# A change to a kernel

A Trainium2 kernel in Tile. Each change is traced through the code before it is run; then its result is given, and at the end why.

## The inputs

From the reference program:

~~~python
D_MODEL = 1024
BATCH = 1
SEQ = 1024
DEPTH = 2
DEC_BATCH = 1
DEC_SEQ = 32
PAST_LEN = 128
CHUNK = 64
N_A = DEPTH // 2
N_B = DEPTH - N_A
D_MIX = D_MODEL
CONV_W = 3
N_HEADS = 16
HEAD_DIM = D_MODEL // N_HEADS
D_ATT = N_HEADS * HEAD_DIM
D_FF = 2816
Q_BLOCK = 128
EPS = 1e-6
kernel_name = "yoco_shortconv_fox_convffn_step"
_drawn_inputs = setup_inputs
def setup_inputs(seed: int = 0) -> dict:
    key = jax.random.key(seed)
    ks = jax.random.split(key, 24)
    f32 = jnp.float32
    nrm = lambda k, shape, s: jax.random.normal(k, shape, f32) * s
    gain = lambda k, shape: 1.0 + 0.01 * jax.random.normal(k, shape, f32)
    w_kv = nrm(ks[9], (D_MODEL, 2 * D_ATT + N_HEADS), D_MODEL ** -0.5)
    w_kv = w_kv.at[:, 2 * D_ATT:].multiply(0.1)
    return {
        "x_prompt": nrm(ks[0], (BATCH, SEQ, D_MODEL), 1.0),
        "x_sample": nrm(ks[1], (DEC_BATCH, DEC_SEQ, D_MODEL), 1.0),
        "state_conv_a": nrm(ks[2], (N_A, DEC_BATCH, CONV_W - 1, D_MIX), 1.0),
        "state_ffn_conv": nrm(ks[3], (DEPTH, DEC_BATCH, CONV_W - 1, 2 * D_FF), 1.0),
        "cache_k": nrm(ks[4], (DEC_BATCH, PAST_LEN, N_HEADS, HEAD_DIM), 1.0),
        "cache_v": nrm(ks[5], (DEC_BATCH, PAST_LEN, N_HEADS, HEAD_DIM), 1.0),
        "cache_logf": jax.nn.log_sigmoid(4.0 + 0.1 * jax.random.normal(ks[6], (DEC_BATCH, PAST_LEN, N_HEADS), f32)),
        "a_norm": gain(ks[7], (N_A, D_MODEL)),
        "w_a_in": nrm(ks[8], (N_A, D_MODEL, 3 * D_MIX), D_MODEL ** -0.5),
        "a_conv_w": nrm(ks[10], (N_A, CONV_W, D_MIX), CONV_W ** -0.5),
        "w_a_out": nrm(ks[11], (N_A, D_MIX, D_MODEL), D_MIX ** -0.5),
        "kv_norm": gain(ks[12], (D_MODEL,)),
        "w_kv": w_kv,
        "b_f": 4.0 + 0.1 * jax.random.normal(ks[13], (N_HEADS,), f32),
        "b_norm": gain(ks[14], (N_B, D_MODEL)),
        "w_q": nrm(ks[15], (N_B, D_MODEL, D_ATT), D_MODEL ** -0.5),
        "w_o": nrm(ks[16], (N_B, D_ATT, D_MODEL), D_ATT ** -0.5),
        "ffn_norm": gain(ks[17], (DEPTH, D_MODEL)),
        "w_ffn_up": nrm(ks[18], (DEPTH, D_MODEL, 2 * D_FF), D_MODEL ** -0.5),
        "ffn_conv_w": nrm(ks[19], (DEPTH, CONV_W, 2 * D_FF), CONV_W ** -0.5),
        "w_ffn_down": nrm(ks[20], (DEPTH, D_FF, D_MODEL), D_FF ** -0.5),
        "final_norm": gain(ks[21], (D_MODEL,)),
    }
def setup_inputs(seed=0):
    import zlib
    import numpy as np
    out = dict(_drawn_inputs(seed))
    spreads = {}
    factors = {'cache_logf': 200.0,
     'a_norm': 3.829,
     'kv_norm': 157.76,
     'b_norm': 200.0,
     'ffn_norm': 26.765,
     'final_norm': 163.425,
     'cache_k': 29.063,
     'cache_v': 37.474}
    for name, (base, spread) in spreads.items():
        noise = np.random.default_rng([zlib.crc32(name.encode()), seed]).standard_normal(out[name].shape)
        drawn = base * np.exp(spread * noise) if base else spread * noise
        out[name] = __import__('jax').numpy.asarray(drawn.astype(out[name].dtype))
    for name, factor in factors.items():
        out[name] = (out[name] * factor).astype(out[name].dtype)
    return out
~~~

## The kernel

This version passes the check below. Parts that the changes do not touch are left out, as marked.

~~~python
from contextlib import ExitStack, contextmanager
from itertools import zip_longest
import numpy as np
import concourse.bass as bass
import concourse.bacc as bacc
import concourse.tile as tile
from concourse import mybir
from concourse.bass_utils import run_bass_kernel_spmd
from concourse.masks import make_identity
F32 = mybir.dt.float32
BF = mybir.dt.bfloat16
F32R = mybir.dt.float32r
AF = mybir.ActivationFunctionType
OP = mybir.AluOpType
D = 1024
SEQ = 1024
DEC = 32
PAST = 128
HEADS = 16
HD = 64
DFF = 2816
EPS = 1e-6
TT = SEQ + DEC
S0 = SEQ
PAD = 2
TC = TT + PAD
CA = ((0, 384), (384, 768), (768, TT))
LO, HI = slice(0, 64), slice(64, 128)
HALF = ((LO, HI), (HI, LO))
CH = ((0, 352), (352, 704), (704, TT))
HALVES = ((0, TT // 2), (TT // 2, TT))
HB = TT // 2
QB = HB // 2
SIDE = TT // 12
WID = TT + 2 * PAD
ENDS = tuple((i, i + TT // 4) for i in range(0, TT, TT // 4))
NK = D // 128
NF = DFF // 128
NP = HEADS // 2
SLOTS = 20
UPSLOTS = 14
NEG = -3.0e38
ORDER = (0, 2, 1, 3)
BANKS = dict(d=(3, 512), s=(2, 1024), o=(1, 512))
UPBANKS = dict(d=(2, 512), p=(3, 1024))
WIDE = ''.join(t * n for t, (n, _) in BANKS.items())
AHEAD = 30
MATMULS = 6
def spread(c, before, less=0):
    cut = [(max(c[0], a), min(c[1], b), i) for i, (a, b) in enumerate(((0, SEQ), (SEQ, TT)), 1)]
    if not before:
        return [(slice(*c), slice(*c))]
    return [(slice(a, b), slice(a + i * before - less, b + i * before - less)) for a, b, i in cut if a < b]
class InOrder:
    def __init__(self, tc, engine):
        self.tc, self.engine = tc, engine
    def __getattr__(self, name):
        f = getattr(self.engine, name)
        return lambda *a, **k: self.tc.keep_in_program_order(f(*a, **k))
class Strict:
    def __init__(self, tc, nc):
        self.nc = nc
        self.tensor, self.vector, self.scalar = (InOrder(tc, e) for e in (nc.tensor, nc.vector, nc.scalar))
    def __getattr__(self, name):
        return getattr(self.nc, name)
class Net:
    def __init__(self, ctx, tc, a):
        self.tc, self.nc, self.a = tc, tc.nc, a
        self.xp = ctx.enter_context(tc.tile_pool(name="xp", bufs=3 * NK))
        self.wp = ctx.enter_context(tc.tile_pool(name="wp", bufs=4))
        self.cp = ctx.enter_context(tc.tile_pool(name="cp", bufs=1))
        self.sm = ctx.enter_context(tc.tile_pool(name="sm", bufs=2))
        self.dr = ctx.enter_context(tc.tile_pool(name="dr", bufs=1, space=bass.MemoryType.DRAM))
        self.wide = True
        self.turn = 0
        self.xd = [[self.dr.tile([128, HB], F32, name=f"xd{m}{i}") for i in range(2)] for m in range(NK)]
        self.last = []
# ... lines 78 to 80 left out
    def strict(self):
        nc, self.nc = self.nc, Strict(self.tc, self.nc)
        yield
        self.nc = nc
    def at(self, steps, fn):
        self.due.setdefault(self.step + steps, []).append(fn)
    def job(self, fn, cost=0.5, wait=0, label=None):
        self.jobs.append((self.step + wait, cost, fn, label))
    def until(self, label):
        while label and any(j[3] == label for j in self.jobs):
            self.jobs.pop(0)[2]()
    def tick(self, room=1.0):
        self.step += 1
        for fn in self.due.pop(self.step, ()):
            fn()
        while self.jobs and room > 0 and self.jobs[0][0] <= self.step:
            _, cost, fn, _ = self.jobs.pop(0)
            fn()
            room -= cost
    def finish(self):
        while self.due:
            self.tick(0)
        for _, _, fn, _ in self.jobs:
            fn()
        self.jobs = []
    def keep(self, name, shape=None, dt=F32):
        return self.xp.tile(shape or [128, TT], dt, name=name, tag="x")
    def slot(self, name, shape=None, dt=F32, tag="slot", bufs=None):
        return self.ph.tile(shape or [128, TT], dt, name=name, tag=tag, **({"bufs": bufs} if bufs else {}))
    def temp(self, name):
        return self.slot(name, None, F32, *self.temps)
    @contextmanager
    def phase(self, bufs, temps=("slot", None), banks=BANKS):
        self.temps, self.banks, self.rtag = temps, banks, ("slot", None) if temps[0] == "slot" else ("rs", 1)
        with (self.tc.tile_pool(name="ph", bufs=bufs) as self.ph,
              self.tc.tile_pool(name="ps", bufs=1, space=bass.MemoryType.PSUM) as self.ps):
            yield
    def spilled(self, m):
        return zip(self.xd[m], (slice(*c) for c in HALVES))
    def spill(self, x, m):
        for d, cs in self.spilled(m):
            self.nc.sync.dma_start(d, x[m][:, cs])
    def load(self, x, m):
        x[m] = self.keep(f"x{m}")
        for d, cs in self.spilled(m):
            self.nc.sync.dma_start(x[m][:, cs], d)
    def bank(self, tag):
        n, w = self.banks[tag]
        return self.ps.tile([128, w], F32, name="pb_" + tag, tag=tag, bufs=n)
    def dbank(self):
        if not self.wide or self.banks is UPBANKS:
            return self.bank("d")
        tag = WIDE[self.turn % len(WIDE)]
        self.turn += 1
        return self.bank(tag)
    def spare(self):
        return "o" if "o" in self.banks else "d"
    def singles(self, but=()):
        tags = [(t, w) for t, (n, w) in self.banks.items() if t not in but for _ in range(n)]
        while True:
            for tag, w in tags[-1:] + tags[:-1]:
                t = self.bank(tag)
                for i in range(0, w, 512):
                    yield t[:, i:i + 512]
    def const(self, name, src, shape):
        t = self.cp.tile(shape, F32, name=name)
        self.nc.sync.dma_start(t, src)
        return t
    def consts(self):
        nc, a = self.nc, self.a
        self.gain = self.const("gain", a["gains"], [128, 6, NK])
        self.kq = self.cp.tile([128, 2, NK], F32, name="kq")
        nc.vector.tensor_copy(self.kq[:, 0], self.gain[:, 2])
        nc.vector.tensor_scalar(self.kq[:, 1], self.gain[:, 3], HD ** -0.5, None, op0=OP.mult)
        self.ident = self.cp.tile([128, 128], F32, name="ident")
        make_identity(nc, self.ident)
        self.ones = self.cp.tile([128, 128], F32, name="ones")
        nc.vector.memset(self.ones, 1.0)
        self.epst = self.cp.tile([128, 1], F32, name="epst")
        nc.vector.memset(self.epst, EPS)
    def staged(self, src, raw=None):
        nc = self.nc
        raw = raw or self.wp.tile([128, NK, 128], F32, name="wraw", bufs=1)
        nc.sync.dma_start(raw, src.rearrange("p (k c) -> p k c", c=128))
        h, l = (self.wp.tile([128, NK, 128], F32R, name=n, tag="w") for n in ("wh", "wl"))
        self.ready.append((h, l))
        yield
        self.nc.scalar.activation(h, raw, AF.Copy)
        yield
        self.nc.vector.tensor_sub(l, raw, h.bitcast(F32))
        yield
    def weights(self, src, gain=None, keep=False, cuts=((0, 8),)):
        nc = self.nc
        raw = self.wp.tile([128, NK, 128], F32, name="wraw", bufs=1)
        src = src.rearrange("p (k c) -> p k c", c=128)
# ... lines 176 to 182 left out
        h, l = (self.keep(n, [128, NK, 128], F32R) if keep else self.wp.tile([128, NK, 128], F32R, name=n, tag="w")
# ... lines 184 to 188 left out
    def split(self, src, name, gain=None, keep=True, cuts=((slice(0, TT), slice(0, TT)),)):
        nc = self.nc
        h, l = ((self.keep if keep else self.slot)(name + i, dt=F32R) for i in "hl")
        for d, p in cuts:
            if gain is None:
                self.high = nc.scalar.activation(h[:, d], src[:, p], AF.Copy)
                nc.vector.tensor_sub(l[:, d], src[:, p], h[:, d].bitcast(F32))
            else:
                self.high = nc.scalar.activation(h[:, d], src[:, p], AF.Copy, scale=gain)
                nc.vector.scalar_tensor_tensor(l[:, d], src[:, p], gain, h[:, d].bitcast(F32),
                                               op0=OP.mult, op1=OP.subtract)
        return h, l
    def chain(self, ps, w, xs, c, ks=None):
        nc = self.nc
        n = len(xs)
        for i in ks or range(n):
            (xh, xl), (wh, wl) = xs[i], w[i]
            nc.tensor.matmul(ps, wh, xh[:, c[0]:c[1]], start=(i == 0), stop=False)
            nc.tensor.matmul(ps, wh, xl[:, c[0]:c[1]], start=False, stop=False)
            nc.tensor.matmul(ps, wl, xh[:, c[0]:c[1]], start=False, stop=(i == n - 1))
    def start(self, acc, fresh):
        self.acc, self.fresh, self.raws, self.rs = acc, fresh, [], None
    def outer(self, w, xs, cuts):
        ps = [self.dbank()[:, :c[1] - c[0]] for c in cuts]
        for k in range(NK):
            for t, c in zip(ps, cuts):
                self.chain(t, w, xs, c, range(k, k + 1))
        return ps
    def unit(self, src, xs, dst, before=0):
        nc = self.nc
        h, l = self.ready.pop(0) if self.ready else self.weights(src)
# ... lines 220 to 234 left out
    def settle(self):
        for r, c in self.rstd(self.acc):
            for t, before in self.raws:
                for p, d in spread(c, before):
                    self.nc.vector.tensor_mul(t[:, d], t[:, d], r[:, p.start - c[0]:p.stop - c[0]])
    def square_add(self, x, acc, m, hurry=False):
        nc = self.nc
        n = x.shape[-1]
        if m == 0:
            nc.scalar.activation(acc, x, AF.Square)
            return lambda: None
        sq = self.temp("sq")[:, :n]
        nc.scalar.activation(sq, x, AF.Square)
        return lambda: (nc.vector if hurry or m == NK - 1 else nc.gpsimd).tensor_add(acc, acc, sq)
    def rstd(self, acc, cuts=CH):
        out = self.rs = self.slot("rstd", None, F32, *self.rtag)
        for c in cuts:
            for _ in self.rstd_steps(acc, out, c):
                pass
            yield out[:, slice(*c)], c
    def rstd_steps(self, acc, out, c, own=False):
        nc = self.nc
        cs, n = slice(*c), (c[1] - c[0]) // SIDE
        def bank():
            return self.bank(self.spare()) if own else self.dbank()
        ps = bank()[:SIDE, :n]
        for i in range(n):
            a = c[0] + i * SIDE
            nc.tensor.matmul(ps[:, i:i + 1], acc[:, a:a + SIDE], self.ones[:, :1], start=True, stop=True)
        e, w, r = (self.sm.tile([SIDE, n], F32, name="n" + k, tag="n" + k, bufs=2) for k in "ewr")
        nc.scalar.activation(e, ps, AF.Sqrt, bias=self.epst[:SIDE], scale=1.0 / D)
        yield
        nc.vector.tensor_scalar(w, ps, -0.5 / D, -0.5 * EPS, op0=OP.mult, op1=OP.add)
        nc.vector.reciprocal(r, e)
        nc.vector.tensor_mul(e, r, r)
        nc.vector.tensor_mul(e, e, w)
        nc.vector.scalar_tensor_tensor(r, e, 1.5, r, op0=OP.add, op1=OP.mult)
        dg = self.diag([SIDE, n, SIDE])
        nc.vector.tensor_mul(dg, self.ident[:SIDE, None, :SIDE].to_broadcast([SIDE, n, SIDE]),
                             r[:, :, None].to_broadcast([SIDE, n, SIDE]))
        yield
        ps = bank()[:, :c[1] - c[0]]
        nc.tensor.matmul(ps, self.ones[:SIDE], dg.rearrange("p n c -> p (n c)"), start=True, stop=True)
        nc.scalar.activation(out[:, cs], ps, AF.Copy)
        yield
    def diag(self, shape):
        return self.temp("dg")[:SIDE, :shape[1] * SIDE].rearrange("p (n c) -> p n c", c=SIDE)
    def tokenwise(self, weight, acts, x, scale, units=(), lag=False):
        g, hurry = len(acts), not units
        banks, wide = self.singles(self.spare()), self.singles()
        acc, out = self.keep("acc"), self.keep("rstd")
        def add(ps, m, c, cs):
            self.nc.vector.tensor_add(x[m][:, cs], x[m][:, cs], ps)
            self.at(1, self.square_add(x[m][:, cs], acc[:, cs], m, hurry))
            if not hurry:
                i = c[0] // HB
                self.nc.sync.dma_start(self.xd[m][i][:, c[0] - i * HB:c[1] - i * HB], x[m][:, cs])
        self.b = {n: [None] * (NK // 2) for n in ("11", "12", "21", "22", "t1", "t2", "t3", "t4")}
        for c in ENDS:
            cs, n = slice(*c), c[1] - c[0]
            early = [next(wide)[:, :n] for _ in range(NK)] if lag and c is ENDS[0] else []
            for m, ps in enumerate(early):
                self.chain(ps, weight(m), acts, c, range(g - 1))
            if c is ENDS[-1]:
                for i, u in enumerate(units):
                    w = self.staged(u, self.keep("wr", [128, NK, 128]) if i else None)
                    next(w)
                    for k in range(2):
                        self.at(3 + 3 * i + k, lambda w=w: next(w))
                for m in range(2 if units else 0):
                    for k, f in enumerate(self.part(x, 0, m)):
                        self.at(NK - 2 + m + k, f)
            for m in range(NK):
                ps = early[m] if early else next(banks)[:, :n]
                self.chain(ps, weight(m), acts, c, range(g - 1, g) if early else None)
                self.tick()
                self.at(1, lambda ps=ps, m=m, c=c, cs=cs: add(ps, m, c, cs))
            steps = self.rstd_steps(acc, out, c, True)
            for k in range(3):
                self.at(3 + k, lambda f=steps: next(f))
            if c is ENDS[-1]:
                self.norm = scale(c, out[:, cs])
            else:
                for f in scale(c, out[:, cs]):
                    self.job(f, 0.45, 9 if c is ENDS[-2] and units else 7)
        for fn in self.due.pop(self.step + 1):
            fn()
        if hurry:
            self.finish()
            for f in self.norm:
                f()
    def part(self, x, i, m):
        n = "21"[m < NK // 2] + "12"[i]
        def high():
            src = x[m][:, slice(*HALVES[i])]
            t = self.b[n][m % (NK // 2)] = (self.slot if n == "12" else self.keep)("b", [128, 2, HB], F32R)
            self.nc.scalar.activation(t[:, 0], src, AF.Copy)
        def low():
            t = self.b[n][m % (NK // 2)]
            self.nc.vector.tensor_sub(t[:, 1], x[m][:, slice(*HALVES[i])], t[:, 0].bitcast(F32))
        return high, low
    def normalise(self, x, gain):
        def one(m, c, r):
            xc = x[m][:, slice(*c)]
            self.nc.vector.scalar_tensor_tensor(xc, xc, self.gain[:, gain, m:m + 1], r, op0=OP.mult, op1=OP.mult)
        def f(c, r):
            return [lambda m=m: one(m, c, r) for m in range(NK)]
        return f
    def result(self, x):
        per = 2
        def some(m, c, r):
            nc, cs, n = self.nc, slice(*c), c[1] - c[0]
            y = self.keep("y", [128, per, n])
            for i in range(per):
                gain = self.gain[:, 5, m + i:m + i + 1]
                if c is ENDS[-1] and m + per < NK:
                    nc.vector.scalar_tensor_tensor(y[:, i], x[m + i][:, cs], gain, r, op0=OP.mult, op1=OP.mult)
                else:
                    nc.scalar.activation(y[:, i], x[m + i][:, cs], AF.Copy, scale=gain)
                    nc.gpsimd.tensor_mul(y[:, i], y[:, i], r)
            nc.sync.dma_start(self.a["o_y"][m:m + per, :, cs].rearrange("m p c -> p m c"), y)
        def f(c, r):
            return [lambda m=m: some(m, c, r) for m in range(0, NK, per)]
        return f
    def resident(self, units):
        ws = [self.weights(u, keep=i > 1) for i, u in enumerate(units)]
        return lambda m: [tuple(t[:, m % 2 * 4 + k] for t in ws[m // 2]) for k in range(4)]
    def halo(self, u, st):
        v = bass.AP(tensor=u.tensor, offset=u.offset, ap=[u.ap[0], [SEQ + PAD, 2], [1, PAD]])
        self.nc.gpsimd.tensor_copy(v, st.rearrange("p (a b) -> p a b", b=2))
    def tail(self, dst, u):
        v = bass.AP(tensor=u.tensor, offset=u.offset + SEQ, ap=[u.ap[0], [PAD + DEC, 2], [1, PAD]])
        self.nc.gpsimd.tensor_copy(dst.rearrange("p (a b) -> p a b", b=2), v)
    def conv(self, u, w):
        y = self.tap(u, w)
        self.taps(y, u, w, 1)
        self.taps(y, u, w, 2)
        return y
    def tap(self, u, w):
        y = self.slot("y", [128, TC])
        self.nc.scalar.activation(y, u[:, 0:TC], AF.Copy, scale=w[:, 0:1])
        return y
    def taps(self, y, u, w, i):
        self.nc.vector.scalar_tensor_tensor(y, u[:, i:i + TC], w[:, i:i + 1], y, op0=OP.mult, op1=OP.add)
    def down(self, units, acts, x, done=None, lag=False):
        for _ in self.down_steps(units, acts, x, done, lag):
            pass
    def down_steps(self, units, acts, x, done=None, lag=False):
        nc, g = self.nc, len(acts)
        tiles, early = {}, {}
        banks = self.singles() if lag else iter(self.dbank, None)
        def wt(i):
            if i // 8 not in tiles:
                tiles[i // 8] = self.weights(units[i // 8])
            h, l = tiles[i // 8]
            return h[:, i % 8], l[:, i % 8]
        def some(m, c, ks=None):
            ps = early.setdefault((m, c), None)
            if ps is None:
                ps = early[m, c] = next(banks)[:, :c[1] - c[0]]
            self.chain(ps, [wt(m * g + k) for k in range(g)], acts, c, ks)
            return ps
        for m in range(2 if lag else 0):
            for c in CH:
                some(m, c, range(g - 1))
        for m in range(NK):
            for c in CH:
# ... lines 402 to 405 left out
                yield
    def normed(self, x, name, gain, first=False):
        acc = (self.slot if first else self.keep)("acc")
        parts = {}
        def f(m, c=(0, TT)):
            if self.late_square(x[m], acc, m, c):
                return
            parts[m] = self.split(x[m], name, None if gain is None else self.gain[:, gain, m:m + 1],
                                  cuts=[(slice(*c),) * 2 for c in (CH if first and m == 0 else ((0, TT),))])
            if c[0] == 0 or m < NK - 1:
                with self.tc.issue_after(self.high.ins):
                    self.square_add(x[m], acc, m)()
        return f, acc, parts
    def late_square(self, x, acc, m, c):
        if m == NK - 1 and c != (0, TT):
            self.square_add(x[:, c[0]:c[1]], acc[:, c[0]:c[1]], m)()
        return c[1] < TT
    def begin(self, x, early, late):
        k2, b = NK // 2, self.b
        us = [self.slot("u", [128, WID]) for _ in range(2)]
        one, two = (slice(*c) for c in HALVES)
        orders = tuple(range(NK)), tuple(k + i for k in range(k2) for i in (0, k2))
        def made(n, k, src, engine=None):
            def high():
                near = n in ("t2", "t4") or n == "t3" and k < 2
                t = b[n][k] = (self.keep if near else self.slot)("b", [128, 2, HB], F32R)
                self.nc.scalar.activation(t[:, 0], src, AF.Copy)
            def low():
                t = b[n][k]
                (engine or self.nc.vector).tensor_sub(t[:, 1], src, t[:, 0].bitcast(F32))
            return high, low
        def first(k):
            p, q = x[k], x[k + k2]
            self.nc.vector.tensor_sub(p[:, one], p[:, two], p[:, one])
            self.nc.gpsimd.tensor_sub(p[:, two], q[:, two], p[:, two])
        def second(k):
            q = x[k + k2]
            self.nc.vector.tensor_sub(q[:, two], q[:, two], x[k][:, one])
            self.nc.gpsimd.tensor_sub(q[:, one], q[:, two], q[:, one])
        t1 = [made("t1", k, x[k][:, one]) for k in range(k2)]
        t2 = [made("t2", k, x[k + k2][:, two]) for k in range(k2)]
        t3 = [made("t3", k, x[k][:, two]) for k in range(k2)]
        t4 = [made("t4", k, x[k + k2][:, one], self.nc.gpsimd) for k in range(k2)]
        for i in range(2):
            c = HALVES[i]
            ps = [self.bank("p").rearrange("p (q c) -> p q c", q=2) for _ in us]
            for n, m in enumerate(orders[i]):
                if i == 0:
                    for j in range(n + 2 if n == 0 else n + 3, min(n + 4, NK)):
                        for k, f in enumerate(self.part(x, 0, j)):
                            self.at(1 + k, f)
                    if n >= 6:
                        self.norms(x, orders[1][2 * n - 12:2 * n - 10])
                elif n < 2:
                    self.norms(x, orders[1][2 * n + 4:2 * n + 6])
                t = b["21"[m < k2] + "12"[i]][m % k2]
                for p, (h, l) in zip(ps, self.ready):
                    w = (h[:, m], l[:, m])
                    for q in range(2):
                        cq = slice(q * QB, (q + 1) * QB)
                        for z, (f, g) in enumerate(((0, 0), (0, 1), (1, 0))):
                            self.nc.tensor.matmul(p[:, q, :QB], w[f], t[:, g, cq], start=(n == 0 and z == 0),
                                                  stop=(n == NK - 1 and z == 2), skip_group_check=True)
                if i and n == 4 or not i and n == 0:
                    next(early)
                self.tick(0.4 if i == 0 or n < 2 else 0.7)
                if i and n % 2:
                    k = n // 2
                    self.job(lambda k=k: first(k), 0.7)
                    self.job(t1[k][0], 0)
                    if k:
                        self.job(t1[k - 1][1], 0.7)
            for u, p in zip(us, ps):
                if i == 0:
                    self.nc.scalar.activation(u[:, PAD:PAD + HB].rearrange("p (q c) -> p q c", q=2), p[:, :, :QB],
                                              AF.Copy)
                else:
                    for d, q, s in self.cuts():
                        self.nc.scalar.activation(u[:, d], p[:, q, s], AF.Copy)
        self.ready = []
        self.job(t1[-1][1], 0.7, label="t1")
        for k in range(k2 + 1):
            if k < k2:
                self.job(lambda k=k: second(k), 0.7)
                self.job(t2[k][0], 0)
            if k:
                self.job(t2[k - 1][1], 0.7, label="t2")
        order = (2, 3, 0, 1)
        for k, last in zip(order + (None,), (None,) + order):
            if k is not None:
                self.job(t3[k][0], 0)
            if last is not None:
                self.job(t3[last][1], 0.7, label="t3")
        todo = late(us)
        todo = iter([todo[i] for i in (0, 4, 1, 2, 3, 5, 6, 7)])
        for k in range(k2 + 1):
            if k < k2:
                self.job(t4[k][0], 0)
            if k:
                self.job(t4[k - 1][1], 0, label="t4")
                cost, f = next(todo)
                self.job(f, cost)
        for cost, f in todo:
            self.job(f, cost)
        return b, us
    def norms(self, x, ms):
        for m in ms:
            self.at(1, self.norm[m])
        for j, m in enumerate(ms):
            for k, f in enumerate(self.part(x, 1, m)):
                self.at(1 + j + k, f)
    def cuts(self):
        a, n = HB + PAD, SEQ - HB - QB
        return ((slice(a, a + QB), 0, slice(0, QB)), (slice(a + QB, a + QB + n), 1, slice(0, n)),
                (slice(WID - DEC, WID), 1, slice(n, QB)))
    def pipeline(self, n, group, make, down, done):
# ... lines 522 to 525 left out
        for gi, g in enumerate(groups):
            mine = []
            for j, i in enumerate(g):
                mine.append(make(i))
                if j == 0 and pend and not (gi == len(groups) - 1):
                    down(*pend, None)
                    pend = None
# ... lines 533 to 536 left out
    def convs(self, state, taps, n):
        t = self.slot("cv", [128, 11, n], F32, "cv", 1)
        st, cw, out = (t[:, i:j].rearrange("p i n -> p (i n)").rearrange("p (n i) -> p n i", n=n)
                       for i, j in ((0, 4), (4, 7), (7, 11)))
        self.nc.sync.dma_start(st, state)
        self.nc.sync.dma_start(cw, taps)
        return st, cw, out
    def mixer(self, x, parts, after):
# ... lines 545 to 547 left out
        def make(t):
# ... lines 549 to 559 left out
            for p, d in spread((0, TT), PAD, PAD):
                nc.vector.tensor_mul(y[:, d], y[:, d], gb[:, p])
            return self.split(y, "act", keep=False, cuts=spread((0, TT), PAD, PAD))
        def down(gi, acts, after):
            units = a["w_out"][4 * gi:4 * gi + 4]
            if after:
                ws = self.resident(units)
                with self.strict():
                    self.tokenwise(ws, acts, x, after, self.first(0))
            else:
                self.down(units, acts, x)
        self.pipeline(NK, 4, make, down, after)
        nc.sync.dma_start(a["o_conv_a"], out)
    def block(self, src, i):
        t = self.slot("wr", [128, NK // 2, 128], F32, "wr", 5)
        self.nc.sync.dma_start(t, src.rearrange("p (k c) -> p k c", c=128)[:, i * 4:i * 4 + 4])
        return t
    def operand(self, src, keep=False):
        nc, shape = self.nc, [128, 2, NK // 2, 128]
        t = self.keep("wk", shape, F32R) if keep else self.wp.tile(shape, F32R, name="wb", tag="w")
        nc.scalar.activation(t[:, 0], src, AF.Copy)
        nc.vector.tensor_sub(t[:, 1], src, t[:, 0].bitcast(F32))
        return t
    def product(self, ps, w, b, begin=True, end=True):
        nc = self.nc
        for q in range(2):
            cs = slice(q * QB, (q + 1) * QB)
            for k, t in enumerate(b):
                for n, (i, j) in enumerate(((0, 0), (0, 1), (1, 0))):
                    nc.tensor.matmul(ps[:, q, :QB], w[:, i, k], t[:, j, cs], start=(begin and k == 0 and n == 0),
                                     stop=(end and k == len(b) - 1 and n == 2), skip_group_check=True)
    def pair(self, top, low, b, us, near=False):
        u = (self.keep if near else self.slot)("u", [128, WID])
        v = self.slot("u", [128, WID])
        us += [u, v]
        mid = self.slot("mid", [128, HB], F32, "mid", 2)
        a11, a12, a21, a22 = self.block(top, 0), self.block(top, 1), self.block(low, 0), self.block(low, 1)
        s1, s2, s3 = (self.slot("ws", [128, NK // 2, 128], F32, "ws", 3) for _ in range(3))
        banks, ops = {}, {}
        def two(t):
            return t.rearrange("p (q c) -> p q c", q=2)
        m, c11, u3 = two(mid), two(u[:, PAD:PAD + HB]), two(v[:, PAD:PAD + HB])
        def operand(i, src, *sums):
            def add():
                for op, dst, x, y in sums:
                    getattr(self.nc.gpsimd, "tensor_" + op)(dst, x, y)
            def split(keep=False):
                ops[i] = self.operand(src, keep)
            return add, split
        def product(i, bank, n, begin=True):
            def f():
                if begin:
                    banks[bank] = two(self.bank("p"))
                self.product(banks[bank], ops[i], b[n], begin=begin)
            return f
        def got(bank):
            return banks[bank][:, :, :QB]
        return (
            (*operand(0, a11), product(0, "p", "11"), lambda: self.nc.scalar.activation(m, got("p"), AF.Copy)),
            (*operand(1, s2, ("add", s1, a21, a22), ("sub", s2, s1, a11)), product(1, "q", "t2"),
             lambda: self.nc.vector.tensor_add(m, m, got("q"))),
            (*operand(2, a12), product(2, "p", "21", False), lambda: self.nc.scalar.activation(c11, got("p"), AF.Copy)),
            (*operand(3, s3, ("sub", s3, a11, a21)), product(3, "q", "t3"),
             lambda: self.nc.vector.tensor_add(u3, m, got("q"))),
            (*operand(4, s1), product(4, "r", "t1"), lambda: self.late(v, u3, got("r"))),
            (*operand(5, a22), product(5, "q", "t4"), lambda: self.nc.vector.tensor_sub(u3, u3, got("q"))),
            (*operand(6, s2, ("sub", s2, a12, s2)), product(6, "r", "22", False), lambda: self.late(u, m, got("r"))),
        )
    def first_pair(self, top, low, b, us):
        todo = self.pair(top, low, b, us)
        later = todo[4][3]
        todo = [todo[i] for i in (0, 4, 2, 1, 3, 5, 6)]
        for i in (3, 4):
            todo[i][0]()
        yield
        for _, operand, _, _ in todo[:2]:
            operand(True)
        yield
        for i, (_, _, product, evict) in enumerate(todo):
            self.until({1: "t1", 3: "t2", 4: "t3", 5: "t4"}.get(i))
            product()
            self.tick(1.4)
            if i + 2 < len(todo):
                if i + 3 == len(todo):
                    todo[-1][0]()
                todo[i + 2][1]()
            if i != 1:
                evict()
            if i == 4:
                later()
            yield
    def late(self, dst, src, ps):
        for d, q, s in self.cuts():
            self.nc.vector.tensor_add(dst[:, d], src[:, q, s], ps[:, q, s])
    def first(self, l):
        return [self.a["w_up"][l, i] for i in (0, NF)]
    def ffn(self, l, x, done):
# ... lines 657 to 659 left out
        def act(t, g, v):
            y = {}
            def taps(i, u, t):
                self.halo(u, st[:, t])
                self.tail(out[:, t], u)
                y[i] = self.tap(u, cw[:, t])
            def last():
                self.nc.vector.tensor_mul(y[1], y[1], y[0])
                h = (self.slot if t % 2 else self.keep)("acth", dt=F32R)
                low = self.slot("actl", dt=F32R)
                for d, p in spread((0, TT), PAD, PAD):
                    self.nc.scalar.activation(h[:, d], y[1][:, p], AF.Copy)
                    self.nc.vector.tensor_sub(low[:, d], y[1][:, p], h[:, d].bitcast(F32))
                acts.append((h, low))
            todo = ((1.0, lambda: taps(0, g, t)),
                    (1.3, lambda: self.taps(y[0], g, cw[:, t], 1)),
                    (1.3, lambda: self.taps(y[0], g, cw[:, t], 2)),
                    (0.3, lambda: self.nc.scalar.activation(y[0], y[0], AF.Silu)),
                    (1.0, lambda: taps(1, v, NF + t)),
                    (1.3, lambda: self.taps(y[1], v, cw[:, NF + t], 1)),
                    (1.3, lambda: self.taps(y[1], v, cw[:, NF + t], 2)),
                    (2.5, last))
            return todo
        acts = []
        for t in range(1, NF):
            if t == 1:
                with self.strict():
                    early = self.first_pair(a["w_up"][l, 1], a["w_up"][l, NF + 1], self.b, later)
                    b, us = self.begin(x, early, lambda us: act(0, *us))
                    for _ in early:
                        pass
                self.finish()
                for _, f in act(1, *later):
                    f()
                fill, n, at, many, lag = iter(()), 0, 0, 4 * NK, 8
                continue
            if t % 2 == 0 and t < NF - 2:
                for _ in fill:
                    pass
                fill, acts, n, at = self.stream(a["w_down"][l, t - 2:t], acts), [], many, -lag
            us = []
            for todo in self.pair(a["w_up"][l, t], a["w_up"][l, NF + t], b, us, t == 2):
                for f in todo:
                    f()
                at += 1
                while n and (many - n) * (14 - lag) < at * many:
                    n -= 1
                    next(fill, None)
            for _, f in act(t, *us):
                f()
            if t % 2:
                lag = 2
        for m in range(NK):
            self.load(x, m)
# ... lines 714 to 716 left out
        else:
            ws = [self.operand(self.block(u, i), n % 2) for n, u in enumerate(units) for i in range(2)]
            with self.strict():
                self.tokenwise(lambda m: [(ws[m][:, 0, k], ws[m][:, 1, k]) for k in range(4)], acts, x,
                               self.result(x), lag=True)
        nc.sync.dma_start(a["o_conv_f"][l], out)
    def stream(self, units, acts):
# ... lines 724 to 738 left out
    def masks(self):
        nc = self.nc
        jp = self.keep("jp", [128, 128], mybir.dt.int32)
        nc.gpsimd.iota(jp, pattern=[[1, 128]], base=0, channel_multiplier=-1)
        self.mask = self.slot("mask", [128, SEQ], BF, "mask", 1)
        nc.vector.memset(self.mask, 0.0)
        nc.vector.tensor_scalar(self.mask[:, SEQ - 128:], jp, 0.0, NEG, op0=OP.is_gt, op1=OP.mult)
# ... lines 746 to 763 left out
        low = self.keep("zl", [H, TT])
# ... lines 765 to 825 left out
        for src, dst, old in ((ek, self.kb, self.cb), (eq, self.qb, None)):
# ... lines 827 to 841 left out
    def scratch(self):
        self.kb, self.qb, self.cb, self.oh, self.ol = (
            self.dr.tile(shape, F32, name=n) for n, shape in (
                ("kbd", [HEADS, 4, TT]), ("qbd", [HEADS, 4, TT]), ("cbd", [HEADS, 4, PAST]),
                ("ohd", [NP, 128, TT]), ("old", [NP, 128, TT])))
    def put(self, dst, src, low=None):
        nc = self.nc
        hi = dst.rearrange("p b (x c) -> p b x c", c=64)[:, :, 0:4:3]
        lo = dst.rearrange("p b (x c) -> p b x c", c=64)[:, :, 1:3]
        v = src.rearrange("p b (x c) -> p b x c", c=64)
        nc.scalar.activation(hi, v, AF.Copy)
        (low or nc.vector).tensor_sub(lo, v, hi.bitcast(F32))
    def stacks(self, h):
        def new(name):
            return self.slot(name, None, F32R, "stk", 4) if h % 3 == 2 else self.keep(name, dt=F32R)
        return {"h": h, **{n: new(n) for n in ("ka", "kb", "qa", "qb")}}
    def fill(self, s, t, c):
        nc, cs, h = self.nc, slice(*c), s["h"]
        self.last.append(nc.sync.dma_start(self.a["o_k"][h // 2][HALF[h % 2][0], cs], t[LO]))
        nc.scalar.activation(s["ka"][LO, cs], t[LO], AF.Copy)
        nc.scalar.activation(s["qa"][HI, cs], t[HI], AF.Copy)
        low = nc.gpsimd if h else nc.vector
# ... lines 864 to 871 left out
    def rows(self, s):
        for n, src in (("kb", self.kb), ("qb", self.qb)):
            self.nc.sync.dma_start(s[n][64:68].bitcast(F32), src[s["h"]])
    def values(self, p, vp, v, c):
        nc = self.nc
        cs = slice(*c)
# ... lines 878 to 902 left out
    def soften(self, blocks, rows):
        nc = self.nc
        nb = len(blocks)
        st = self.sm.tile([128, 6], F32, name="st", bufs=6)
# ... lines 907 to 935 left out
        order = self.order(s["h"])
# ... lines 937 to 943 left out
        def av(b, pt, n):
            for h in range(2):
                for kt in (2 * b, 2 * b + 1):
                    off = (kt - 2 * b) * 256
                    m = min(256, n - off)
                    nc.tensor.matmul(ob[:, 256 - m:], vt[:, kt], pt[:, h * 512 + off:h * 512 + off + m],
                                     start=(kt == 0 and h == 0), stop=(kt == 2 * j + 1 and h == 1),
                                     skip_group_check=True)
# ... lines 952 to 992 left out
    def sample(self, heads, s):
# ... lines 994 to 1024 left out
        for i in range(2):
            self.join(heads[i]["h"], ob[:, i * DEC:(i + 1) * DEC], [S0], DEC)
    def order(self, h):
        return tuple(range(4)) if h == HEADS - 1 else ORDER
    def attend(self):
# ... lines 1030 to 1046 left out
        for cost in self.mix(*pend, self.acts[-1]):
            yield HEADS - 1, cost
    def gather(self, p, starts=None):
        nc = self.nc
        acts = [self.keep("act", dt=F32R) for _ in "hl"]
        for t, src in zip(acts, (self.oh, self.ol)):
            t = t.bitcast(F32)
            if starts is None:
                nc.sync.dma_start(t, src[p])
                continue
            nc.sync.dma_start(t[0:64], src[p][0:64])
            for cs in [slice(c, c + 256) for c in starts] + [slice(SEQ, TT)]:
                nc.sync.dma_start(t[64:128, cs], src[p][64:128, cs])
        return acts
    def weave(self, main, total, fillers):
        head, at, n = None, 0.0, 0
# ... lines 1063 to 1109 left out
        def keys(h):
            s = self.stacks(h)
            self.heads.append(s)
            s["v"] = self.vs[h // 2]
            yield from dense(a["w_kq"][h], (self.kq[:, 0], self.kq[:, 1]), lambda t, c: self.fill(s, t, c))
        def values(p):
            vp = self.vs[p] = self.slot("vp", [128, NK + 1, 256], F32R, "vp", 2)
            yield from dense(a["w_v"][p], (self.gain[:, 2],), lambda t, c: self.values(p, vp, t, c))
        def outs():
            with self.tc.issue_after(self.last[-3].ins):
                acts = [self.gather(p) for p in range(4)]
            for m in range(NK):
                with self.tc.issue_after(self.last[-1].ins):
                    self.load(x, m)
            self.acts = [self.gather(p) for p in range(4, 6)]
            yield from self.down_steps(a["w_o"][:4], acts, x)
        def mixed(h, vals, n):
            yield from keys(h)
            self.rows(self.heads[h])
            for _ in range(n):
                next(vals, None)
                yield
        half = {}
        def fillers(h):
            if h == HEADS - 1:
                return 3 * NK, outs()
            p = h // 2 + 1
            if p < NP and h % 2 == 0:
                half[p] = values(p)
            n = (4 if h % 2 else 8) if p < NP else 0
            return 12 + n, mixed(h + 1, half.get(p), n)
        def first():
            yield from values(0)
            yield from keys(0)
# ... lines 1144 to 1164 left out
        f, acc, parts = net.normed(x, "x", 0, True)
# ... lines 1166 to 1170 left out
        f, acc, parts = net.normed(x, "x", None)
        def put_away(m, c):
            f(m, c)
            if c[1] == TT:
                net.spill(x, m)
# ... lines 1176 to 1181 left out
def cols(v):
    v = np.asarray(v)
    n = v.shape[-1] // 128
    return np.ascontiguousarray(np.moveaxis(v.reshape(v.shape[:-1] + (n, 128)), -1, 0))
def up_units(w):
    w = np.asarray(w)
    m = w.shape[1] // 128
    return np.ascontiguousarray(w.reshape(w.shape[0] // 128, 128, m, 128).transpose(2, 1, 0, 3)).reshape(m, 128, -1)
def down_units(w, sizes=(4, 4)):
    w = np.asarray(w)
    k = w.shape[0] // 128
    t = w.reshape(k, 128, w.shape[1] // 128, 128)
    out = []
    edges = np.cumsum((0,) + sizes)
    for i, j in zip(edges, edges[1:]):
        b = t[i:j].transpose(2, 0, 1, 3).reshape(-1, 128, 128)
        out.append(b.reshape(-1, 8, 128, 128).transpose(0, 2, 1, 3).reshape(-1, 128, 1024))
    return np.ascontiguousarray(np.concatenate(out))
def state(s):
    s = cols(s)
    return np.ascontiguousarray(np.concatenate([np.zeros_like(s), s], axis=1).transpose(0, 2, 1))
# ... lines 1203 to 1227 left out
OUTS = {
# ... lines 1229 to 1231 left out
def kernel(**inputs):
# ... lines 1233 to 1235 left out
    for n, v in ins.items():
        arrays[f"in_{n}"] = v
        args[n] = nc.dram_tensor(f"in_{n}", v.shape, mybir.dt.from_np(v.dtype), kind="ExternalInput").ap()
    for n, shape in OUTS.items():
        args[n] = nc.dram_tensor(f"out_{n}", shape, F32, kind="ExternalOutput").ap()
# ... lines 1241 to 1246 left out
    def tokens(v):
        t = v.reshape(-1, TT).T
        return c(t[:SEQ]), c(t[S0:])
# ... lines 1250 to 1261 left out
~~~

## The check

Each version is built for the chip and then run in the instruction-level simulator with its race detector on. The run must end, and the outputs must be finite and agree with the reference within bounds. A version can fail by a data race, a semaphore race, a deadlock, NaN or inf, wrong values, a read of memory that it has not written, or a refusal by the build. The simulator fills memory that was never written with NaN and refuses most reads of bytes that still belong to an earlier tile. Tile gives a tile its slot at its first write; tiles of one tag take their slots in the order in which the code first writes them, while other ready work may be reordered; a deadlock over slots is found when the kernel is built. The race detector takes semaphore waits and drains, with what follows from them, as order. Queue order serves between TensorE's matmuls and transposes, except in the row-tile case below; on another engine it does not order a compute instruction's write after an earlier compute instruction's read, whatever the distance. It also counts as data races, when nothing orders them, two engines on one PSUM bank and 32-partition quadrant, reads included; two matmuls from different row tiles of one tiling mode into one bank and quadrant; and two Pool instructions in which different Q7 cores both read or both write the same 16 partitions, the cores being counted from each operand's start partition. A wait on an engine's compute instruction covers its earlier compute instructions. Most reads of SBUF or PSUM bytes last written under another tensor's name are refused, padding included.

## Change 1, to the kernel above

~~~diff
--- before.py
+++ after.py
@@ -285,7 +285,7 @@
         acc, out = self.keep("acc"), self.keep("rstd")
         def add(ps, m, c, cs):
             self.nc.vector.tensor_add(x[m][:, cs], x[m][:, cs], ps)
-            self.at(1, self.square_add(x[m][:, cs], acc[:, cs], m, hurry))
+            self.at(1, self.square_add(x[m][:, cs], acc[:, cs], m, hurry or c is ENDS[-1]))
             if not hurry:
                 i = c[0] // HB
                 self.nc.sync.dma_start(self.xd[m][i][:, c[0] - i * HB:c[1] - i * HB], x[m][:, cs])
@@ -311,7 +311,7 @@
                 self.at(1, lambda ps=ps, m=m, c=c, cs=cs: add(ps, m, c, cs))
             steps = self.rstd_steps(acc, out, c, True)
             for k in range(3):
-                self.at(3 + k, lambda f=steps: next(f))
+                self.at((2 if c is ENDS[-1] else 3) + k, lambda f=steps: next(f))
             if c is ENDS[-1]:
                 self.norm = scale(c, out[:, cs])
             else:
@@ -425,27 +425,29 @@
         us = [self.slot("u", [128, WID]) for _ in range(2)]
         one, two = (slice(*c) for c in HALVES)
         orders = tuple(range(NK)), tuple(k + i for k in range(k2) for i in (0, k2))
-        def made(n, k, src, engine=None):
+        def made(n, k, src):
             def high():
                 near = n in ("t2", "t4") or n == "t3" and k < 2
                 t = b[n][k] = (self.keep if near else self.slot)("b", [128, 2, HB], F32R)
                 self.nc.scalar.activation(t[:, 0], src, AF.Copy)
             def low():
                 t = b[n][k]
-                (engine or self.nc.vector).tensor_sub(t[:, 1], src, t[:, 0].bitcast(F32))
+                self.nc.vector.tensor_sub(t[:, 1], src, t[:, 0].bitcast(F32))
             return high, low
         def first(k):
+            p = x[k]
+            self.nc.vector.tensor_sub(p[:, one], p[:, two], p[:, one])
+        def second(k):
             p, q = x[k], x[k + k2]
-            self.nc.vector.tensor_sub(p[:, one], p[:, two], p[:, one])
-            self.nc.gpsimd.tensor_sub(p[:, two], q[:, two], p[:, two])
-        def second(k):
+            self.nc.vector.tensor_sub(p[:, two], q[:, two], p[:, two])
+            self.nc.vector.tensor_sub(q[:, two], q[:, two], p[:, one])
+        def third(k):
             q = x[k + k2]
-            self.nc.vector.tensor_sub(q[:, two], q[:, two], x[k][:, one])
-            self.nc.gpsimd.tensor_sub(q[:, one], q[:, two], q[:, one])
+            self.nc.vector.tensor_sub(q[:, one], q[:, two], q[:, one])
         t1 = [made("t1", k, x[k][:, one]) for k in range(k2)]
         t2 = [made("t2", k, x[k + k2][:, two]) for k in range(k2)]
         t3 = [made("t3", k, x[k][:, two]) for k in range(k2)]
-        t4 = [made("t4", k, x[k + k2][:, one], self.nc.gpsimd) for k in range(k2)]
+        t4 = [made("t4", k, x[k + k2][:, one]) for k in range(k2)]
         for i in range(2):
             c = HALVES[i]
             ps = [self.bank("p").rearrange("p (q c) -> p q c", q=2) for _ in us]
@@ -454,10 +456,10 @@
                     for j in range(n + 2 if n == 0 else n + 3, min(n + 4, NK)):
                         for k, f in enumerate(self.part(x, 0, j)):
                             self.at(1 + k, f)
-                    if n >= 6:
-                        self.norms(x, orders[1][2 * n - 12:2 * n - 10])
-                elif n < 2:
-                    self.norms(x, orders[1][2 * n + 4:2 * n + 6])
+                    if n >= 5:
+                        self.norms(x, orders[1][2 * n - 10:2 * n - 8])
+                elif n < 1:
+                    self.norms(x, orders[1][6:8])
                 t = b["21"[m < k2] + "12"[i]][m % k2]
                 for p, (h, l) in zip(ps, self.ready):
                     w = (h[:, m], l[:, m])
@@ -486,26 +488,24 @@
         self.job(t1[-1][1], 0.7, label="t1")
         for k in range(k2 + 1):
             if k < k2:
-                self.job(lambda k=k: second(k), 0.7)
+                self.job(lambda k=k: second(k), 1.4)
                 self.job(t2[k][0], 0)
             if k:
                 self.job(t2[k - 1][1], 0.7, label="t2")
-        order = (2, 3, 0, 1)
-        for k, last in zip(order + (None,), (None,) + order):
-            if k is not None:
-                self.job(t3[k][0], 0)
-            if last is not None:
-                self.job(t3[last][1], 0.7, label="t3")
-        todo = late(us)
-        todo = iter([todo[i] for i in (0, 4, 1, 2, 3, 5, 6, 7)])
         for k in range(k2 + 1):
             if k < k2:
+                self.job(t3[k][0], 0)
+            if k:
+                self.job(t3[k - 1][1], 0.7, label="t3")
+        for k in range(k2 + 1):
+            if k < k2:
+                self.job(lambda k=k: third(k), 0.7)
                 self.job(t4[k][0], 0)
             if k:
-                self.job(t4[k - 1][1], 0, label="t4")
-                cost, f = next(todo)
-                self.job(f, cost)
-        for cost, f in todo:
+                self.job(t4[k - 1][1], 0.7, label="t4")
+        todo = late(us)
+        for i in (0, 4, 1, 2, 3, 5, 6, 7):
+            cost, f = todo[i]
             self.job(f, cost)
         return b, us
     def norms(self, x, ms):
@@ -588,7 +588,7 @@
                 for n, (i, j) in enumerate(((0, 0), (0, 1), (1, 0))):
                     nc.tensor.matmul(ps[:, q, :QB], w[:, i, k], t[:, j, cs], start=(begin and k == 0 and n == 0),
                                      stop=(end and k == len(b) - 1 and n == 2), skip_group_check=True)
-    def pair(self, top, low, b, us, near=False):
+    def pair(self, top, low, b, us, near=False, engine=None):
         u = (self.keep if near else self.slot)("u", [128, WID])
         v = self.slot("u", [128, WID])
         us += [u, v]
@@ -602,7 +602,7 @@
         def operand(i, src, *sums):
             def add():
                 for op, dst, x, y in sums:
-                    getattr(self.nc.gpsimd, "tensor_" + op)(dst, x, y)
+                    getattr(engine or self.nc.gpsimd, "tensor_" + op)(dst, x, y)
             def split(keep=False):
                 ops[i] = self.operand(src, keep)
             return add, split
@@ -626,14 +626,14 @@
             (*operand(6, s2, ("sub", s2, a12, s2)), product(6, "r", "22", False), lambda: self.late(u, m, got("r"))),
         )
     def first_pair(self, top, low, b, us):
-        todo = self.pair(top, low, b, us)
+        todo = self.pair(top, low, b, us, engine=self.nc.vector)
         later = todo[4][3]
         todo = [todo[i] for i in (0, 4, 2, 1, 3, 5, 6)]
-        for i in (3, 4):
-            todo[i][0]()
         yield
+        todo[3][0]()
         for _, operand, _, _ in todo[:2]:
             operand(True)
+        todo[4][0]()
         yield
         for i, (_, _, product, evict) in enumerate(todo):
             self.until({1: "t1", 3: "t2", 4: "t3", 5: "t4"}.get(i))
@@ -691,7 +691,7 @@
                 self.finish()
                 for _, f in act(1, *later):
                     f()
-                fill, n, at, many, lag = iter(()), 0, 0, 4 * NK, 8
+                fill, n, at, many, lag = iter(()), 0, 0, 4 * NK, 10
                 continue
             if t % 2 == 0 and t < NF - 2:
                 for _ in fill:
~~~

### Trace

**Step 1. The hunks.**
1. `tokenwise.add`: for `ENDS[-1]`, the add of squares into `acc` moves from Pool to Vector.
2. The `rstd_steps` of `ENDS[-1]` start at 2+k instead of 3+k.
3. `begin.made/first/second/third`: every subtraction is now on Vector. `p[:, two]` moves from `first` to `second`, and `q[:, one]` moves to `third`.
4. `norms` is called at n=5, 6, 7 of half 0 and n=0 of half 1.
5. Job order after half 1: t3 goes 0,1,2,3 instead of `(2, 3, 0, 1)`. t4 gets its own Vector jobs, and the `late(us)` jobs come last. The tiles are the "b" tiles, in `keep` (pool `xp`, tag "x") or `slot`.
6. `pair`/`first_pair`: an `engine` argument, so the sums into `s1`, `s2`, `s3` run on Vector in the first pair. Two of those sums move after the first `yield`.
7. `ffn`: the initial `lag` goes from 8 to 10.

**Step 2. Hunks 1 and 2: does `rstd` read `acc` before the last square is added?**
Call S the step after the tick of m=7. The closing `for fn in self.due.pop(self.step + 1)` runs `add` for m=7 while `self.step` is still S. Its `self.at(1, ...)` therefore lands in a new list for S+1. The first rstd step is at S+2, so the accumulation is emitted first. Vector can read and write these SBUF tiles, and Tile tracks the dependency. In the hurry case `finish` drains S+1, then S+2 to S+4, before the norms. The order holds.

**Step 3. Hunk 4: do the norms and parts come in time?**
The first tick of `begin` is S+1. The rstd steps run at S+2, S+3 and S+4. At n=5 the step is S+5, so `norms` puts the norms of m=0 and 4 at S+6, after rstd. The `high` of part 0 is at S+6, and that of part 4 is at S+7.

The `ENDS[-2]` norm jobs were made at S-8 with wait 9, so they start at S+1. Room 0.4 against cost 0.45 admits one per tick: m=0 at S+1, m=4 at S+5, m=7 at S+8.
- Middle trip, n=6: m=1 and 5. The high of 5 is at S+8, and its `ENDS[-2]` norm is at S+6.
- n=7: m=2 and 6. The high of 6 is at S+9, and its norm is at S+7.
- Half 1, n=0: m=3 and 7. The high of 7 is at S+10, and its norm is at S+8.

Half 1 uses `orders[1]` = 0,4,1,5,2,6,3,7. The last use, m=7 at n=7, comes long after S+11, so every tile exists by then.

**Step 4. Hunk 3: are the values the same?**
Old: p1 = p2-p1, p2 = q2-p2, q2 = q2-p1, q1 = q2-q1. New: `first` gives p1. `second` gives p2 from the old q2 and then q2 from the new p1. `third` gives q1 from the new q2. t1 reads p1, t2 reads q2, t3 reads p2 and t4 reads q1, each after its update. The arithmetic is unchanged, and both operands of each subtraction are full-height SBUF tiles.

**Step 5. Hunk 5: does every tile of tag "x" find a slot?**
`xp` has `bufs=3 * NK` = 24, and `keep` always uses tag "x". Holders when the t2 jobs run:
- `x[0..7]`: 8. For layer 1 they come from `load`, which calls `self.keep`.
- Parts "11", "21" and "22": 4 each, so 12. Only "12" goes to `slot`. All three are read by `pair` for every later t, so they stay.
- t2: `near = n in ("t2", "t4") or ...` puts all 4 in `keep`.

The sum is 8 + 12 + 4 = 24. The two "wk" operands of `first_pair` also pass through this tag. They are freed by products 0 and 1, and the "t1" product comes after `until("t1")`. `acc`, `rstd` and "wr" end earlier. So t2 can be placed, but it fills the pool exactly.

**Step 6. What frees a slot for t3?**
Unchanged: `near` is true for `n == "t3" and k < 2`, so t3[0] and t3[1] are `keep` tiles, while t3[2] and t3[3] are `slot` tiles.

In the old order (2, 3, 0, 1), t3[2] and t3[3] were written to "slot". Their lows were the last reads of `x[2]` and `x[3]`, which freed two "x" slots for t3[0] and t3[1]. Then `x[0]` and `x[1]` freed two for t4[0] and t4[1], and `x[4]` and `x[5]` served t4[2] and t4[3].

In the new order the first job is `t3[0][0]`, whose `high` first-writes a `keep` tile as the 25th holder. Candidates for release:
- `x[0]`: its last reads are t3[0]'s own high and low, and the low reads the high's output. It cannot go first.
- `x[1]`: t3[1] is also `keep`, and is first written after t3[0] in the same tag.
- `x[2]`, `x[3]`: their last readers are t3[2] and t3[3], later in program order. Their highs are on Scalar behind t3[0]'s high, and `with self.strict()` wraps Scalar in `keep_in_program_order`.
- `x[4..7]`: read by `third` and t4. The t4 tiles are `keep`, first written after t3[0].
- Parts "11", "21", "22" and t2: read by the pairs for t ≥ 2, which are emitted later and are in program order on TensorE.

No holder can leave before t3[0] is written.

**Step 7. Could the count be too high?**
Each "b" tile, `[128, 2, HB]`, takes a full slot. Layer 0's x allocation is left out. For layer 1, `outs` calls `self.load(x, m)`, so the 8 are printed there. The earlier design agrees with a full pool: after t4 the b tiles hold 12+4+2+4 = 22, and t=2's near `u` and even `acth` bring that to 24. An earlier schedule of t3[2] does not rescue it, because the strict order on Scalar forbids passing t3[0].

**Step 8. Hunks 6 and 7.**
`s3 = a11 - a21` and `s1`, `s2` now run on Vector. These sums follow the blocks' DMA loads under Tile's tracking. Item 1 in the reordered list has `operand(4, s1)`, and `todo[3][0]()` writes `s1` before `operand(True)` reads it. The remaining sum, `a12 - s2`, still comes after s2's operand. `lag` only shifts when `fill` advances, and `stream` is left out. Nothing decisive is seen here.

**Step 9. Weighing.**
Values, rstd timing and norm order hold. The removed `order = (2, 3, 0, 1)` was what released `x[2]` and `x[3]` before t3[0] and t3[1] needed slots of tag "x". With 24 of 24 held, the write of t3[0] waits on releases that come only after it. A slot cycle on every schedule is expected, found when the kernel is built.

Verdict before the run: it deadlocks (chance of passing: 6 in 100).

### Result

The version deadlocked.

~~~text
DeadlockException: Deadlock detected!
Tile wraw_11845 (needed by I-11846, InstDMACopy from kernel.py::177) is waiting for a slot of tag 'wraw' (without tag= or offset=, a tile's tag is its name) of pool 'wp' (bufs=1); all of that tag's slots are held by wraw_11741.
Tile wr_4093 (needed by I-4094, InstDMACopy from kernel.py::575) is waiting for a slot of tag 'wr' (without tag= or offset=, a tile's tag is its name) of pool 'ph' (bufs=5); all of that tag's slots are held by wr_3495, wr_3499, wr_4087, wr_4089, wr_4091.
Tile b_3926 (needed by I-3927, InstActivation from kernel.py::59) is waiting for a slot of tag 'x' of pool 'xp' (bufs=24); all of that tag's slots are held by b_3408, b_3430, b_3505, b_3507, b_3532, b_3555, b_3574, b_3590, b_3624, b_3645, b_3670, b_3690, b_3879, b_3887, b_3892, b_3897, x0_99, x1_100, x2_101, x3_102, x4_103, x5_104, x6_105, x7_106.
If the tiles on a line above must be live at the same time, raise bufs= for their tag or give some of them another tag.
  line 1241, in kernel: with tile.TileContext(nc, schedule_with_timeline_sim=True) as tc, ExitStack() as ctx:
~~~

## Trying a fix

Step 6 found this fault. In the third tile line, `b_3926` is t3[0]; the 24 holders of tag 'x' are `x0_99` to `x7_106`, twelve parts and four t2 tiles. `wraw_11845` and `wr_4093` likely only queue behind it. The t3 order needs restoring.

~~~diff
--- before.py
+++ after.py
@@ -493,9 +493,10 @@
             if k:
                 self.job(t2[k - 1][1], 0.7, label="t2")
-        for k in range(k2 + 1):
-            if k < k2:
+        order = (2, 3, 0, 1)
+        for k, last in zip(order + (None,), (None,) + order):
+            if k is not None:
                 self.job(t3[k][0], 0)
-            if k:
-                self.job(t3[k - 1][1], 0.7, label="t3")
+            if last is not None:
+                self.job(t3[last][1], 0.7, label="t3")
         for k in range(k2 + 1):
             if k < k2:
~~~

The lows of t3[2] and t3[3] release `x[2]` and `x[3]` for t3[0] and t3[1]; `x[0]` and `x[1]` then serve t4[0] and t4[1], whose lows release `x[4]` and `x[5]` for t4[2] and t4[3]. Each release precedes its taker in code. Tag "x" still peaks at 24, and "slot" stays near 13. The left-out `stream` with `lag` 10 and the moved Vector sums remain the risk, a modest one. Chance of passing: 86 in 100.

The patched version passed the check.

The run confirms that the restored t3 order removes the slot cycle; the patched version was not run on a chip. The patch cures the fault. It gives up only the new order 0, 1, 2, 3 of the t3 jobs, and no other printed place needs mending. The run prints no slot counts, so "near 13" for tag "slot" stays unconfirmed. The other hunks passed together, and none was tested alone.

## Why change 1 failed

A tile that finds every slot of its tag held waits until a holder is released. With every slot of the tag held, one holder's last use must therefore be able to run before the new tile's first write. Here the strict order on Scalar turns that into a demand on program order, because a reader kept behind that write cannot run first. Before the change, `order = (2, 3, 0, 1)` protected these lines: t3[2] and t3[3] go to `slot`, so they needed no "x" tile and ended the reads of two.

On a chip. The build stops while the instructions are being ordered, so no program exists and nothing reaches a chip.

The trace in hindsight. The forecast of a deadlock was right. Steps 5 and 6 decided it, and their conclusions hold. Step 6 says that the pairs for t ≥ 2 are in program order on TensorE, but they are traced outside `with self.strict()`, so the printed code does not keep them so. What holds them back is tag order: their "p" banks are first written after the bank of the first pair's product that reads t3[0].

Step 7's recount is consistent: `pair` is given the same `b` for every t ≥ 2 and reads t2, t3 and t4 again, so the 22 "b" tiles are still held when t=2 asks for its near `u`.

Step 1 miscounts at "Two of those sums move after the first `yield`": two `add` calls move, and they hold three sums, into `s1`, `s2` and `s3`. This does not touch the verdict.

The message settles the doubt about layer 0's left-out allocation: `x[0]` to `x[7]` hold slots of tag "x" there too. Step 8 left `stream` open; the patched version keeps hunks 6 and 7 unchanged and passed.

To carry over. When jobs that first-write tiles of a full tag are reordered under a kept program order, list the holders at each first write and check that one can have its last use before it, allowing for tiles that go to another tag.
